# A change to a kernel

A Trainium2 kernel in raw Bass. Each change is traced through the code before it is run; then its result is given, and at the end why.

## The inputs

From the reference program:

~~~python
D_MODEL = 1024
BATCH = 1
SEQ = 256
DEPTH = 2
DEC_BATCH = 8
DEC_SEQ = 1
PAST_LEN = 256
PAGE_SIZE = 128
F32 = jnp.float32
EPS = 1e-6
POOL_WIDTH = D_MODEL // 4
POOL_GROUPS = 4
POOL_GROUP_WIDTH = POOL_WIDTH // POOL_GROUPS
POOL_WINDOWS = (2, 4, 8, 16)
POOL_PREV = max(POOL_WINDOWS) - 1
DIFF_HEADS = 4
DIFF_HEAD_DIM = D_MODEL // 16
DIFF_V_DIM = 2 * DIFF_HEAD_DIM
QK_WIDTH = DIFF_HEADS * 2 * DIFF_HEAD_DIM
ATTN_WIDTH = DIFF_HEADS * DIFF_V_DIM
Q_BLOCK = 128
SSM_WIDTH = D_MODEL // 4
SSM_GROUP_CH = 16
SSM_GROUPS = SSM_WIDTH // SSM_GROUP_CH
SSM_STATE = 64
DT_MIN = 0.001
DT_MAX = 0.1
IN_WIDTH = POOL_WIDTH + 2 * QK_WIDTH + ATTN_WIDTH + SSM_WIDTH
MIX_WIDTH = POOL_WIDTH + ATTN_WIDTH + SSM_WIDTH
NUM_BUCKETS = 32
MAX_EXACT = NUM_BUCKETS // 2
MAX_DISTANCE = 128
N_EXPERTS = 64
TOP_K = 8
N_EXPERT_GROUPS = 8
TOPK_GROUPS = 4
D_EXPERT = D_MODEL // 4
D_SHARED = D_EXPERT
ROUTED_SCALE = 2.5
kernel_name = 'hybrid_pool_diffattn_s5_moe_step'
~~~

The reference program's inputs, by name, type and shape:

~~~text
x_prompt: float32 [1, 256, 1024]
x_sample: float32 [8, 1, 1024]
cache_k: float32 [21, 2, 128, 4, 128]
cache_v: float32 [21, 2, 128, 4, 128]
state_pool: float32 [8, 2, 15, 256]
state_ssm_re: float32 [8, 2, 16, 64]
state_ssm_im: float32 [8, 2, 16, 64]
page_table: int32 [8, 2]
c_prompt: float32 [1, 1024]
c_sample: float32 [8, 1024]
rel_bias: float32 [32, 4]
w_ada: float32 [2, 1024, 6144]
b_ada: float32 [2, 6144]
norm1_g: float32 [2, 1024]
norm2_g: float32 [2, 1024]
final_g: float32 [1024]
w_in: float32 [2, 1024, 2048]
w_out: float32 [2, 1024, 1024]
pool_w: float32 [2, 4, 64, 64]
pool_scale: float32 [2, 256]
lam_q1: float32 [2, 64]
lam_k1: float32 [2, 64]
lam_q2: float32 [2, 64]
lam_k2: float32 [2, 64]
subln_g: float32 [2, 128]
ssm_a_re: float32 [2, 16, 64]
ssm_a_im: float32 [2, 16, 64]
ssm_log_dt: float32 [2, 16]
ssm_b_re: float32 [2, 16, 64, 16]
ssm_b_im: float32 [2, 16, 64, 16]
ssm_c_re: float32 [2, 16, 16, 64]
ssm_c_im: float32 [2, 16, 16, 64]
ssm_d: float32 [2, 256]
glu_w: float32 [2, 256, 256]
glu_b: float32 [2, 256]
router_w: float32 [2, 1024, 64]
router_bias: float32 [2, 64]
exp_w_gate: float32 [2, 64, 1024, 256]
exp_w_up: float32 [2, 64, 1024, 256]
exp_w_down: float32 [2, 64, 256, 1024]
shared_w_gate: float32 [2, 1024, 256]
shared_w_up: float32 [2, 1024, 256]
shared_w_down: float32 [2, 256, 1024]
~~~

## The kernel

This version passes the check below. Parts that the changes do not touch are left out, as marked.

~~~python
import math
import numpy as np
import concourse.bass as bass
from concourse import mybir
F32 = mybir.dt.float32
I32 = mybir.dt.int32
U32 = mybir.dt.uint32
ACT = mybir.ActivationFunctionType
ALU = mybir.AluOpType
AX = mybir.AxisListType
P = 128
D = 1024
KD = D // P
DEPTH = 2
NP_ = 256
NS = 8
T = NP_ + NS
NC = 1 + NS
EPS = 1e-6
POOL_W, HEADS, HD, VD = 256, 4, 64, 128
# ... lines 21 to 25 left out
ORDER = [C_U, C_U + 1, *range(C_U)]
SG, SN, SCH = 16, 64, 16
SC = SG * SN // P
# ... lines 29 to 31 left out
NE, TOPK, NG, TOPG = 64, 8, 8, 4
PG = NE // NG
assert TOPK == 8 and PG == 8
SCALE_R = 2.5
SEG = 2048
ADA_SEGS, IN_SEGS, OUT_SEGS = 6 * D // 256, IN_W // 256, D // 256
# ... lines 38 to 48 left out
NARROW_FILLS = NARROW_SHARED + 1
assert WIDE_FILLS % 2 == 0 and NARROW_FILLS % 2 == 0
B = 64
# ... lines 52 to 67 stand in the diff
TOP = 16384
PAD = 4096
assert BLOCKS * B < TOP and T * TOPK < PAD
# ... lines 71 to 88 left out
K_ONE = K_LAM + 2 * DEPTH
K_BEFORE = K_ONE + P
K_FIRST = K_BEFORE + P
# ... lines 92 to 99 stand in the diff
    c[:, K_ID:K_ID + P] = np.eye(P)
    t = np.arange(NP_)
    for half in range(4):
        rows = slice(64 * (half % 2), 64 * (half % 2) + 64)
        cols = slice(K_INV + NP_ * (half // 2), K_INV + NP_ * (half // 2) + NP_)
# ... lines 105 to 127 left out
    c[:, K_FIRST:K_FIRST + NE] = TOP - B * e
    c[:, K_SPARE:K_SPARE + NE] = B * (NE - 1 - e)
    token = P * np.arange(3)[None, :, None] + i[:, None, None]
# ... lines 131 to 137 stand in the diff
class Signal:
    def __init__(self, sem, per_layer, first=0):
        self.sem, self.per_layer, self.first = sem, per_layer, first
    def by(self, layer, k):
        return layer * self.per_layer + self.first + k
# ... lines 143 to 146 left out
        self.eng, self.sem, self.made = eng, sem, 0
# ... lines 148 to 155 left out
def program(nc, a, out):
# ... lines 157 to 164 left out
    def placed(name, of, first, shape, dt):
        return nc.alloc_sbuf_tensor_at(name, shape, dt, offset=places[of] + 4 * first)
    def sem(name):
        return keep(nc.semaphore(name))
    def sig(name, per_layer):
        return Signal(sem(name), per_layer)
    cst = sb("cst", [P, K_END])
# ... lines 172 to 180 left out
    cosT = sb("cosT", [P, SC, NP_])
    oT = sb("oT", [P, HEADS, T])
    rowsP = sb("rowsP", [P, 4, 512])
    biasT = sb("biasT", [P, HEADS, NP_])
    biasS = sb("biasS", [ROWS, PAST + 1])
    scratch = sb("scratch", [P, 4224])
# ... lines 187 to 195 left out
    cT = sb("cT", [P, 2, 2, P])
# ... lines 197 to 207 left out
    rowsS = sb("rowsS", [NS, 14 * P])
# ... lines 209 to 221 left out
    stS = sb("stS", [P, 2, NS, SC])
# ... lines 223 to 229 left out
    ps = keep(nc.psum_tensor("ps", [P, 8, 512], F32))
    skew = nc.dram_tensor("skew", (HEADS * P * BUCKET_COLS,), F32, kind="Internal").ap()
    hrows = nc.dram_tensor("hrows", (T, D), F32, kind="Internal").ap()
    yrows_k = nc.dram_tensor("yrows_k", (T * TOPK, D), F32, kind="Internal").ap()
# ... lines 234 to 255 left out
    rot = scratch[:, 0:3072].rearrange("p (a j t) -> p a j t", a=6, j=2)
    hs = scratch[:, 3072:3072 + 4 * T].rearrange("p (r j t) -> p r j t", r=2, j=2)
    yv = scratch[:, 3072:3072 + 2 * T].rearrange("p (a t) -> p a t", a=2)
    zv = scratch[:, 3072 + 2 * T:3072 + 4 * T].rearrange("p (a t) -> p a t", a=2)
    gv = yv
    bb = scratch[:, 3072:3328].rearrange("p (r k c) -> p r k c", r=2, k=SC)
    crow2 = scratch[:, 3328:3840].rearrange("p (r t n) -> p r t n", r=2, t=2)
    pe64 = mixT[0:ROWS, 2:5, :].rearrange("p k t -> p (k t)")[:, 0:PAST + 1]
    comb = mixT[0:ROWS, 2:5, :].rearrange("p k t -> p (k t)")[:, 2 * T:2 * T + NS * HEADS]
    selb = oT[0:NS, :, :].rearrange("p a b -> p (a b)")[:, 0:NS * P].rearrange("p (b q) -> p b q", b=NS)
    relbs = placed("relbs", "mixT", HEADS * P, [32, NS, HEADS, 2], F32)
# ... lines 267 to 270 left out
    act_sh = scratch[:, 0:2 * T].rearrange("p (f t) -> p f t", f=2)
    scT = scratch[0:NE, 2 * T:3 * T]
    PICK = 3 * T
    pick_b = scratch[:, PICK:PICK + 3 * TOPK * BLOCKS].rearrange("p (t k b) -> p t k b", t=3, k=TOPK)
    ROW = PICK + 3 * TOPK * BLOCKS
    pick_a = [scratch[:, ROW:ROW + TOPK * B].rearrange("p (k r) -> p k r", k=TOPK),
              *(placed(f"pick_a{n}", "oT", TOPK * B * n, [P, TOPK, B], F32) for n in range(2))]
    order = placed("order", "bbT", 0, [P, 3, NE], F32)
    spare_upto = placed("spare_upto", "bbT", 3 * NE, [P, NE], F32)[:, :]
    spare_e = placed("spare_e", "bbT", 4 * NE, [P, SPARE], F32)[:, :]
# ... lines 281 to 299 stand in the diff
    gflat = placed("gflat", "qk", NS, [NS * TOPK, 1], F32)
    shared_p = rowsP[:, :, :].rearrange("p a b -> p (a b)").rearrange("p (c t) -> p c t", c=KD)
    shared_s = i0t[:, 0]
    ysum = [placed("ysum0", "cosT", 0, [P, D], F32), placed("ysum1", "rowsP", D, [P, D], F32)]
    ysam = placed("ysam", "rowsP", 0, [NS * TOPK, D], F32)
    ypart_at = [("narrow", 0), ("narrow", SEG), ("vbuf", 0), ("vbuf", SEG), ("mixT", 0), ("hT", 0), ("kbuf", 0), ("sinT", 0)]
    ypart = [[placed(f"ypart{t}{g}", *ypart_at[2 * g + t], [P, 2, D], F32) for g in range(4)] for t in range(2)]
    cflat = cosT[:, :, :].rearrange("p a b -> p (a b)")
# ... lines 308 to 312 left out
    idx_f = cflat[:, 592:592 + BLOCKS]
# ... lines 314 to 409 left out
    out_last_used = sig("out_last_used", 1)
    raw_loaded = [sig(f"raw_loaded{r}", 32 * len(MAIN_RAW[r])) for r in range(NRAW)]
    down_loaded = [sig(f"down_loaded{r}", 16 * len(MAIN_DOWN[r])) for r in range(NDOWN)]
# ... lines 413 to 427 stand in the diff
    moe_turned = sig("moe_turned", KD)
    x_ready = sig("x_ready", 1)
    cache_stored = sem("cache_stored")
# ... lines 431 to 436 left out
    def raw_at_step(layer, n):
        if STEPS[n] >= NE:
            o = SPARE_STEPS.index(n)
            return spare_raw[o % 2].sem, spare_raw[o % 2].by(layer, 32 * (o // 2 + 1))
        return raw_loaded[n % NRAW].sem, raw_loaded[n % NRAW].by(layer, 32 * (MAIN_RAW[n % NRAW].index(n) + 1))
    def down_at_step(layer, n):
        if STEPS[n] >= NE:
            o = SPARE_STEPS.index(n)
            return spare_down[o % 2].sem, spare_down[o % 2].by(layer, 16 * (o // 2 + 1))
# ... lines 446 to 453 stand in the diff
    def modrow_at(q):
        if q < ADA_FIRST:
            return modrow[:, q % 2, :]
        return rowsP[:, 2 + q % 2, :] if q in ADA_IN else modrow_late[:, q % 4, :]
# ... lines 458 to 461 left out
    def first_parameters(eng, layer, part=None):
# ... lines 463 to 480 left out
    def mid_parameters(eng, layer, part=None):
# ... lines 482 to 495 left out
    def late_parameters(eng, layer, part=None):
# ... lines 497 to 514 left out
    def _(sp):
# ... lines 516 to 532 left out
        def wide_fill(layer, f):
            ada, win = a["w_ada"][layer], a["w_in"][layer]
            wait_wide(layer, f)
            for j in range(2):
                if f == 0:
                    sp.dma_start(seg(wide[:, 0, j]), columns(win, ORDER[2 * j] // 2)).then_inc(wide_loaded[0], 16)
                elif f < WIDE_IN:
                    first = ORDER[4 * f] * P
# ... lines 541 to 568 left out
        for layer in range(DEPTH):
# ... lines 570 to 589 left out
            for j, name in enumerate(("shared_w_gate", "shared_w_up")):
                sp.dma_start(seg(wide[:, 1, j]), a[name][layer].rearrange("(k p) n -> p k n", p=P)).then_inc(wide_loaded[1], 16)
            def gate_up(n):
                b = STEPS[n]
                if n == 0:
                    sp.wait_ge(attn_mixed.sem, attn_mixed.by(layer, HEADS))
                elif n == 1:
                    sp.wait_ge(ada_late.sem, ada_late.by(layer, WIDE_ADA - ADA_FIRST))
                    sp.wait_ge(ssm_mixed.sem, ssm_mixed.by(layer, 1))
                elif n == 2:
                    sp.wait_ge(out_first_used.sem, out_first_used.by(layer, 1))
                elif n == 3:
                    sp.wait_ge(hrows_stored.sem, hrows_stored.by(layer, 48))
# ... lines 603 to 609 stand in the diff
            def down(n):
                b = STEPS[n]
                if n == 0:
                    sp.wait_ge(out_last_used.sem, out_last_used.by(layer, 1))
                elif n == 1:
                    sp.wait_ge(out_made.sem, out_made.by(layer, KD))
                elif n == 2:
                    sp.wait_ge(sh_down.sem, sh_down.by(layer, KD))
# ... lines 618 to 624 stand in the diff
            for n in range(NSTEP + 2):
                if n < NSTEP and STEPS[n] < NE:
                    gate_up(n)
# ... lines 628 to 631 left out
                if n >= 2 and STEPS[n - 2] < NE:
                    down(n - 2)
                if n == PARAMS_STEP and layer + 1 < DEPTH:
                    sp.wait_ge(params_free, layer + 1)
                    sp.wait_ge(cache_stored, layer + 2)
                if n >= PARAMS_STEP and layer + 1 < DEPTH:
                    two = range(2 * (n - PARAMS_STEP), 2 * (n - PARAMS_STEP) + 2)
                    first_parameters(sp, layer + 1, two)
                    mid_parameters(sp, layer + 1, [m - N_FIRST for m in two])
# ... lines 641 to 647 stand in the diff
            ytok_k = yrows_k.rearrange("(t k) n -> t k n", k=TOPK)
            sp.dma_start(ysam[:, :], yrows_k[TOPK * NP_:TOPK * T, :]).then_inc(ysam_loaded.sem, 16)
            for g in range(4):
# ... lines 651 to 655 left out
        yrows = projT[:, :, :].rearrange("p a b -> p (a b)")[:, 0:3 * D].rearrange("p (a b) -> p a b", a=3)
# ... lines 657 to 662 left out
    def _(pool):
# ... lines 664 to 673 left out
        gp.memset(placed("rowsS_all", "rowsS", 0, [P, 14 * P], F32)[:, :], 0.0)
# ... lines 675 to 688 left out
        for layer in range(DEPTH):
# ... lines 690 to 705 left out
            for n, w in enumerate(WINDOWS):
# ... lines 707 to 709 left out
                rows_, c = slice(64 * (n % 2), 64 * (n % 2) + 64), n // 2
# ... lines 711 to 732 left out
            for n, name in enumerate(("k_prompt", "v_prompt")):
                o = out[name].rearrange("b l s h d -> b l s (h d)")
                for t in range(2):
                    store(o[0, layer, P * t:P * t + P, :], rowsP[:, 2 * n + t, :])
            store(out["pool_prompt"][0, layer], poolrow[:, :])
            store(out["k_sample"].rearrange("b l s h d -> l b (s h d)")[layer], rowsS[:, 512:1024])
            store(out["v_sample"].rearrange("b l s h d -> l b (s h d)")[layer], rowsS[:, 1024:1536])
            ps_o = out["pool_sample"].rearrange("b l t c -> l b t c")
            store(ps_o[layer, :, PREV - 1, :], rowsS[:, 1536:1792])
# ... lines 742 to 745 left out
            for r, name in enumerate(("ssm_re_prompt", "ssm_im_prompt")):
                store(out[name][0, layer].rearrange("(k g) n -> k (g n)", g=2), strow[SC * r:SC * r + SC, 0, :])
            for r, name in enumerate(("ssm_re_sample", "ssm_im_sample")):
# ... lines 749 to 757 left out
                load(hrows_stored.sem, hrows[P * t:P * t + n, :], htok[0:n, t, :])
            def gather(n):
                b = STEPS[n]
# ... lines 761 to 772 stand in the diff
                pool.indirect_dma_start(dst, None, a[name].rearrange(v, p=P),
                                        bass.IndirectOffsetOnAxis(ap=idx_w[:, o:o + 1], axis=0),
                                        bounds_check=P * NE * (layer + 1) - 1, oob_is_err=False).then_inc(loaded[place % 2].sem, 16)
            pool.wait_ge(rows_ready.sem, rows_ready.by(layer, 1))
            pool.wait_ge(hrows_stored.sem, hrows_stored.by(layer, 48))
            for n in range(4):
                gather(n)
            assert STEPS[2] >= NE
            pool.wait_ge(spare_ready.sem, spare_ready.by(layer, 1))
# ... lines 782 to 812 stand in the diff
        mm = nc.tensor.matmul
        def turn(dst, src, n):
            return nc.tensor.transpose(dst, src, ident[0:n, 0:n])
        def times_one(dst, src, n):
            return mm(dst, src, ident[0:n, 0:n], start=True, stop=True)
        pe.wait_ge(start_loaded, 16 * 8)
        for k in range(KD):
            if k >= 4:
                pe.wait_ge(x_part.sem, k - 3)
            for t in range(3):
                n = P if t < 2 else NS
                ins = turn(ps[:, k % 4, P * t:P * t + n], xrows[0:n, t, P * k:P * k + P], n)
            ins.then_inc(start_ready, 1)
        pe.wait_ge(start_vector, 1)
        for h in range(HEADS):
            mm(ps[:, 4 + h, 0:PAST + 1], relbw[:, h, :], cst[0:32, K_BKT:K_BKT + PAST + 1],
# ... lines 829 to 831 left out
        for k in range(KD):
            turn(ps[:, 0, NC * k:NC * k + NC], xrows[0:NC, 3, P * k:P * k + P], NC)
        turn(ps[:, 1, 0:KD], poolrow[0:KD, 0:P], KD)
        mm(ps[0:ROWS, 2, 0:PAST + 1], relbs[:, :, :, :].rearrange("p a b c -> p (a b c)"),
           cst[0:32, K_BKT:K_BKT + PAST + 1], start=True, stop=True).then_inc(start_ready, 1)
        def warm(bank, n):
            for _ in range(n):
                mm(ps[:, bank, 0:NP_], ones, cst[:, 0:NP_], start=True, stop=True, skip_group_check=True)
# ... lines 840 to 865 left out
        def ada_turn(layer, q, bank, first):
            pe.wait_ge(ada_copied.sem, ada_copied.by(layer, q + 1))
            rows_ = modrow_at(q)
# ... lines 869 to 882 left out
        def turn_first(layer):
            pe.wait_ge(params_first.sem, params_first.by(layer, 16 * N_FIRST))
            turn(ps[:, 7, 0:R_ALL], prow[:, :], R_ALL).then_inc(rows_turned.sem, 1)
        def turn_mid(layer, bank):
            pe.wait_ge(params_mid.sem, params_mid.by(layer, 16 * N_MID))
            pe.wait_ge(rows_copied.sem, rows_copied.by(layer, 1))
            turn(ps[:, bank, 0:P], hrow[:, :], P).then_inc(rows_turned.sem, 1)
# ... lines 890 to 899 left out
        for layer in range(DEPTH):
            def W(s, k=1):
                pe.wait_ge(s.sem, s.by(layer, k))
            warm(5, 7 if layer > 0 else 4)
            def drive(p):
                if p >= 1:
                    W(bu_used, p)
                for j in range(2):
                    c = 2 * p + j
                    rows_ = slice(32 * (c % 4), 32 * (c % 4) + 32)
# ... lines 910 to 923 left out
            def read_out(p):
                W(hs_ready, p + 1)
                for j in range(2):
                    c = 2 * p + j
                    cols = slice(32 * (c % 4), 32 * (c % 4) + 32)
                    for r in range(2):
                        ins = mm(ps[cols, 4 + c // 4, 0:T], cT[:, r, c // 4, cols], hs[:, r, j, :],
                                 start=r == 0, stop=r == 1, skip_group_check=True,
                                 tile_position=(0, 32 * (c % 4)))
                ins.then_inc(y_made.sem, 1)
            def mix_pool(c):
# ... lines 935 to 940 left out
                mm(ps[:, 7, 0:T], poolw[:, c, :], pooled[:, c, :], start=True, stop=True).then_inc(pool_made.sem, 1)
# ... lines 942 to 949 left out
            for i, c in enumerate(ORDER):
# ... lines 951 to 955 left out
                if f == 0:
                    w, first = wide[:, 0, i // 2 % 2].rearrange("p (k n) -> p k n", k=KD), P * (i % 2)
                else:
                    w, first = wide[:, f % 2, :, :].rearrange("p j (k n) -> p (j k) n", k=KD // 2), P * (i % 4)
# ... lines 960 to 1030 left out
            turn(ps[:, 6, P:2 * P], stS[:, :, :, :].rearrange("p a b c -> p (a b c)"), P).then_inc(st_turned.sem, 1)
# ... lines 1032 to 1060 left out
            def scores(n):
# ... lines 1062 to 1065 left out
                for m in range(2):
                    rows_ = slice(HD * m, HD * m + HD)
# ... lines 1068 to 1080 left out
            mm(ps[0:NS, 7, 64:96], aps[:, :], comb[:, :], start=True, stop=True).then_inc(dec_weights.sem, 1)
            scores(2)
            def decode_values(b):
# ... lines 1084 to 1088 left out
                if b == NS - 1:
                    ins = mm(ps[0:32, 5, :], wself[:, :], rowsS[:, 1024:1536], start=False, stop=True, skip_group_check=True,
                             tile_position=(0, 0))
# ... lines 1092 to 1159 left out
            for h in range(HEADS):
                ins = mm(ps[32 * h:32 * h + 32, 4, 0:T], ones[:, 0:32], osq[:, h, :], start=True, stop=True,
                         skip_group_check=True, tile_position=(0, 32 * h))
# ... lines 1163 to 1168 left out
            for h in range(HEADS):
                mm(ps[:, SPREAD_BANK[h], 0:T], ones[32 * h:32 * h + 1, :], oroot[32 * h:32 * h + 1, :], start=True, stop=True,
                   skip_group_check=True, tile_position=(32 * h, 0)).then_inc(o_spread.sem, 1)
# ... lines 1172 to 1201 left out
            for f in range(4):
# ... lines 1203 to 1207 left out
                if f == 0:
                    W(chosen_ready)
                    before = cst[:, K_BEFORE:K_BEFORE + P]
                    for t in range(4):
                        dst = ps[:, 6, NE * t:NE * t + NE]
                        for u in range(min(t, 2) + 1):
                            ins = mm(dst, before if u == t else ones, chosen[:, u, :], start=u == 0, stop=u == t, skip_group_check=True)
                        if t == 3:
                            ins = mm(dst, ones[0:NS, :], chosen[0:NS, 2, :], start=False, stop=True, skip_group_check=True)
                    ins.then_inc(places_made.sem, 1)
            for t in range(3):
                n = P if t < 2 else NS
                W(picks_ready, t + 1)
                for k in range(TOPK):
                    for h in range(2):
                        ins = mm(ps[64 * h:64 * h + 64, 6, 256:256 + BLOCKS], pick_a[t][0:n, k, :], pick_b[0:n, t, k, :],
                                 start=t + k == 0, stop=(t, k) == (2, TOPK - 1), skip_group_check=True, tile_position=(0, 64 * h))
# ... lines 1225 to 1229 left out
            for c in range(KD):
                if c >= 3:
                    W(sh_copied, c - 2)
# ... lines 1233 to 1275 stand in the diff
            W(ysam_loaded, 16)
            W(gsel_ready)
            for c in range(KD):
                ins = mm(ps[:, c, NP_:T], ysam[:, P * c:P * c + P], gsel[:, :], start=True, stop=True, skip_group_check=True)
# ... lines 1280 to 1284 left out
            for c in range(KD):
                turn(ps[:, c, 0:P], ysum[0][:, P * c:P * c + P], P)
            W(y_summed, 2)
            for c in range(KD):
                turn(ps[:, c, P:2 * P], ysum[1][:, P * c:P * c + P], P).then_inc(moe_turned.sem, 1)
# ... lines 1290 to 1294 left out
        for t in range(3):
            n = P if t < 2 else NS
            for g in range(2):
                for k in range(4):
                    ins = turn(ps[0:n, 1 + 2 * t + g, P * k:P * k + P], hT[:, 4 * g + k, P * t:P * t + n], P)
            ins.then_inc(last["turned"], 1)
    @block.scalar
    def _(se):
        act_ = nc.scalar.activation
# ... lines 1304 to 1307 left out
        act_(xrows[0:NC, 3, :], xrows[0:NC, 3, :], ACT.Silu).then_inc(start_silu, 1)
# ... lines 1309 to 1323 left out
        def prepare_exp(layer):
            se.wait_ge(rows_copied.sem, rows_copied.by(layer, 1))
            for h in range(2):
                rows_ = slice(SN * h, SN * h + SN)
# ... lines 1328 to 1340 left out
        def root(bank):
            act_(rstd[:, :], ps[:, bank, 0:T], ACT.Sqrt, bias=epsilon, scale=1.0 / D).then_inc(sd_ready.sem, 1)
        def shift(layer, first, c0):
            for k in range(KD):
                se.wait_ge(h_scaled.sem, h_scaled.by(layer, first + k + 1))
                act_(hT[:, k, 0:NP_], hT[:, k, 0:NP_], ACT.Identity, bias=modT[:, c0 + k, 0:1]).then_inc(h_ready.sem, 1)
        def sines(layer, p):
# ... lines 1348 to 1351 left out
            act_(cosT[:, 2 * p:2 * p + 2, :], a1, ACT.Sin, bias=quarter, scale=-1.0).then_inc(sines_ready.sem, 1)
# ... lines 1353 to 1363 left out
        for layer in range(DEPTH):
            def W(s, k=1):
                se.wait_ge(s.sem, s.by(layer, k))
# ... lines 1367 to 1448 left out
            def copy_values(h):
                W(pv_made, h + 1)
                act_(oT[:, h, 0:NP_], ps[:, 4, 0:NP_], ACT.Copy).then_inc(pv_copied.sem, 1)
# ... lines 1452 to 1478 left out
            act_(osq[:, :, NP_:T], oT[:, :, NP_:T], ACT.Square).then_inc(o_squared.sem, 1)
# ... lines 1480 to 1498 left out
            act_(act_sh[:, :, :], ps[:, 0:2, 0:T], ACT.Silu).then_inc(sh_silu.sem, 1)
            se.wait_ge(cache_stored, layer + 2)
            for c in range(KD):
                W(sh_down, c + 1)
                bank = (4, 5, 7)[c % 3]
# ... lines 1504 to 1518 stand in the diff
                    ada_copy(layer + 1, q, q % 2)
            square(x_part, squares_1, layer + 1)
        se.wait_ge(sumsq.sem, sumsq.by(DEPTH, 1))
        root(0)
        yrows = projT[:, :, :].rearrange("p a b -> p (a b)")[:, 0:3 * D].rearrange("p (a b) -> p a b", a=3)
# ... lines 1524 to 1529 left out
    def _(dve):
        v = nc.vector
        ts, tt, stt, cp = v.tensor_scalar, v.tensor_tensor, v.scalar_tensor_tensor, v.tensor_copy
# ... lines 1533 to 1536 left out
        cp(relbw[:, :, :], relb[:, :].unsqueeze(2).to_broadcast([32, HEADS, P]))
        for m in range(2):
            ins = cp(relbs[:, :, :, m], relb[:, :].unsqueeze(1).to_broadcast([32, NS, HEADS]))
        ins.then_inc(start_vector, 1)
        for k in range(KD):
            dve.wait_ge(start_ready, k + 1)
            cp(xT[:, k, :], ps[:, k % 4, 0:T]).then_inc(x_part.sem, 1)
# ... lines 1544 to 1569 left out
        def prepare_first(layer):
            dve.wait_ge(rows_turned.sem, rows_turned.by(layer, 1))
            cp(pT[:, :], ps[:, 7, 0:R_ALL]).then_inc(rows_copied.sem, 1)
# ... lines 1573 to 1587 left out
        def prepare_angle(layer):
# ... lines 1589 to 1597 left out
            ts(S(4), S(4), -3.1415925, 3.1415925, ALU.max, ALU.min).then_inc(angle_ready.sem, 1)
# ... lines 1599 to 1651 left out
        def angles(layer, p):
# ... lines 1653 to 1667 left out
            ts(a0, a0, -3.1415925, 3.1415925, ALU.max, ALU.min).then_inc(angle_ready.sem, 1)
# ... lines 1669 to 1675 left out
        for layer in range(DEPTH):
            def W(s, k=1):
                dve.wait_ge(s.sem, s.by(layer, k))
# ... lines 1679 to 1730 left out
            def pool_samples():
# ... lines 1732 to 1735 left out
                for n, w in enumerate(WINDOWS):
                    rows_, c = slice(64 * (n % 2), 64 * (n % 2) + 64), n // 2
                    ins = v.tensor_reduce(pooled[rows_, c, NP_:T], ueS[rows_, c, :, PREV + 1 - w:], AX.X, ALU.add)
                chain(ins)
                for n, w in enumerate(WINDOWS):
                    rows_, c = slice(64 * (n % 2), 64 * (n % 2) + 64), n // 2
# ... lines 1742 to 1807 left out
            ts(sm[0:ROWS, 9:10], sm[0:ROWS, 8:9], -1.0, None, ALU.mult).then_inc(dec_max.sem, 1)
# ... lines 1809 to 1822 left out
            for n in range(2 * HEADS):
# ... lines 1824 to 1826 left out
                if n == 6:
                    W(dec_o_turned)
                    for h in range(HEADS):
                        ins = cp(oT[:, h, NP_:T], ps[:, 5, 32 * h:32 * h + 32].rearrange("p (b h) -> p h b", h=HEADS)[:, h, :])
# ... lines 1831 to 1840 left out
            for h in range(HEADS):
                W(o_spread, h + 1)
                stt(mixT[:, 2 + h, :], ps[:, SPREAD_BANK[h], 0:T], sm[:, 7:8], oT[:, h, :], ALU.mult, ALU.mult)\
# ... lines 1844 to 1848 left out
                chain(stt(xT[:, c, 0:NP_], ps[:, OUT_BANK[c % 4], 0:NP_], g[:, 0:1], xT[:, c, 0:NP_], ALU.mult, ALU.add))
                tt(xT[:, c, NP_:T], xT[:, c, NP_:T], sm[:, 32 + 8 * (c % 2):40 + 8 * (c % 2)], ALU.add).then_inc(out_added.sem, 1)
# ... lines 1851 to 1867 stand in the diff
            W(mod_ready, 3)
            W(scores_turned)
            v.memset(chosen[:, 2, :], 0.0)
            cp(scr[:, 0:2, :], ps[:, 6, 0:2 * NE].rearrange("p (t e) -> p t e", t=2))
            chain(cp(scr[0:NS, 2, :], ps[0:NS, 6, 2 * NE:3 * NE]))
# ... lines 1873 to 1878 left out
            low = cst[:, K_LOW:K_LOW + NG * NG].rearrange("p (i j) -> p i j", i=NG)
# ... lines 1880 to 1890 left out
            chain(ts(rank[:, :, :], rank[:, :, :], float(TOPG), NEG, ALU.is_ge, ALU.mult))
# ... lines 1892 to 1900 left out
            ts(chosen[0:NS, 2, :], masked[0:NS, 2, :], 2 * NEG, None, ALU.is_le).then_inc(chosen_ready.sem, 1)
# ... lines 1902 to 1920 left out
            chain(ts(o8, t8[:, :, :], -1.0, float(TOP), ALU.mult, ALU.add))
            chain(ts(b8, o8, 1.0 / B, -(B - 1) / (2 * B), ALU.mult, ALU.add))
            chain(ts(b8, b8, ROUND, ROUND, ALU.add, ALU.subtract))
            chain(stt(p8, b8, -float(B), o8, ALU.mult, ALU.add))
            iota = cst[:, K_T:K_T + P]
            dst8 = cst[:, K_DST:K_DST + 3 * TOPK].rearrange("p (t k) -> p t k", t=3)
            for t in range(3):
                n = P if t < 2 else NS
                tt(pick_a[t][0:n, :, :], iota[0:n, 0:B].unsqueeze(1).to_broadcast([n, TOPK, B]),
                   p8[0:n, t, :].unsqueeze(2).to_broadcast([n, TOPK, B]), ALU.is_equal)
                chain(tt(pick_b[0:n, t], iota[0:n, 0:BLOCKS].unsqueeze(1).to_broadcast([n, TOPK, BLOCKS]),
                         b8[0:n, t, :].unsqueeze(2).to_broadcast([n, TOPK, BLOCKS]), ALU.is_equal))
                tt(pick_b[0:n, t], pick_b[0:n, t], dst8[0:n, t, :].unsqueeze(2).to_broadcast([n, TOPK, BLOCKS]), ALU.mult)\
# ... lines 1934 to 1938 left out
            table = ps[:, 6, 256:256 + BLOCKS]
            chain(ts(idx_f, table, 1.0 / TOPK, PAD / TOPK - 0.4375, ALU.mult, ALU.add))
            chain(ts(idx_f, idx_f, ROUND, ROUND, ALU.add, ALU.subtract))
# ... lines 1942 to 1960 stand in the diff
            def gates(t):
                if t < 0:
                    dve.wait_ge(cache_stored, layer + 2)
                    chain(ts(kept, order[:, :, :], 0.0, None, ALU.is_gt))
                    chain(tt(scr[:, :, :], scr[:, :, :], kept, ALU.mult))
                    chain(v.tensor_reduce(gsum[:, :], scr[:, :, :], AX.X, ALU.add))
                    chain(ts(gsum[:, :], gsum[:, :], 1e-30, None, ALU.max))
                    chain(v.reciprocal(gsum[:, :], gsum[:, :]))
                    for u in range(3):
                        ins = ts(scr[:, u, :], scr[:, u, :], gsum[:, u:u + 1], SCALE_R, ALU.mult, ALU.mult)
                    chain(ins)
                    return
                chain(tt(gate_of, order[:, t, :].unsqueeze(1).to_broadcast([P, TOPK, NE]),
                         t8[:, t, :].unsqueeze(2).to_broadcast([P, TOPK, NE]), ALU.is_equal))
                chain(tt(gate_of, gate_of, scr[:, t, :].unsqueeze(1).to_broadcast([P, TOPK, NE]), ALU.mult))
                ins = v.tensor_reduce(gk[:, t, :], gate_of, AX.X, ALU.add)
                if t == 2:
# ... lines 1978 to 2012 stand in the diff
                for t in range(2):
                    W(y_loaded[g][t], 16)
                    for k in (2 * g, 2 * g + 1):
                        part, gate = ypart[t][g][:, k % 2, :], gk[:, t, k:k + 1]
                        if k == 0:
                            link = ts(ysum[t][:, :], part, gate, None, ALU.mult)
# ... lines 2019 to 2021 left out
                        if k < TOPK - 1:
# ... lines 2023 to 2054 left out
    arrays, ins = {}, {}
# ... lines 2056 to 2058 left out
        ins[name] = nc.dram_tensor(f"in_{name}", x.shape, mybir.dt.from_np(x.dtype), kind="ExternalInput").ap()
# ... lines 2060 to 2063 left out
~~~

## The check

Each version is built for the chip and then run in the instruction-level simulator with its race detector on. The run must end, and the outputs must be finite and agree with the reference within bounds. A version can fail by a data race, a semaphore race, a deadlock, NaN or inf, wrong values, a read of memory that it has not written, or a refusal by the build. The simulator fills memory that was never written with NaN and refuses most reads of bytes that still belong to an earlier tile.

## Change 1, to the kernel above

~~~diff
--- before.py
+++ after.py
@@ -52,16 +52,17 @@
 SPARE = T * TOPK // (B + 1)
 BLOCKS = NE + SPARE
 assert NE // 2 == SPARE == 32
-SPARE_AT = [(int(f"{s:05b}"[::-1], 2) + 4) % SPARE for s in range(SPARE)]
+SPARE_AT = [8 * (o % 4) + (o // 4 + 4) % 8 for o in range(SPARE)]
 STEPS = [b for e in range(NE) for b in ([e, NE + SPARE_AT.index(e // 2)] if e % 2 == 1 else [e])]
 assert sorted(STEPS) == list(range(BLOCKS))
 NSTEP = len(STEPS)
-NRAW, NDOWN, NX, NY = 5, 4, 8, 4
+NPAIR = NSTEP // 2
+NRAW, NDOWN, NX, NT, NY = 5, 4, 8, 4, 2
 STEP_OF_RAW = [max(range(r, NSTEP, NRAW)) for r in range(NRAW)]
 assert STEP_OF_RAW[2] < STEP_OF_RAW[4] < NSTEP - 1
 EARLY_RAW = [1, 2, 3, 4]
 OUT_BANK, SPREAD_BANK = [5, 7, 0, 1], [2, 3, 4, 6]
-PARAMS_STEP, PREP_STEP = 16, 40
+PARAMS_STEP, PREP = 16, 20
 MAIN_RAW = [[n for n in range(r, NSTEP, NRAW) if STEPS[n] < NE] for r in range(NRAW)]
 SPARE_STEPS = [n for n in range(NSTEP) if STEPS[n] >= NE]
 MAIN_DOWN = [[n for n in range(r, NSTEP, NDOWN) if STEPS[n] < NE] for r in range(NDOWN)]
@@ -92,8 +93,7 @@
 K_SPARE = K_FIRST + NE
 K_DST = K_SPARE + NE
 K_ROW = K_DST + 3 * TOPK
-K_Y = K_ROW + DEPTH
-K_SUM = K_Y + 1
+K_SUM = K_ROW + DEPTH
 K_END = K_SUM + 32
 def shape_constants():
     c = np.zeros((P, K_END), np.float32)
@@ -131,7 +131,6 @@
     c[:, K_DST:K_DST + 3 * TOPK] = (TOPK * token + np.arange(TOPK) - PAD).reshape(P, -1)
     for l in range(DEPTH):
         c[:, K_ROW + l] = P * NE * l + i
-    c[:, K_Y] = 2 * PAD + i // 64
     for q in range(4):
         c[32 * q + np.arange(32), K_SUM + np.arange(32)] = 1.0
     return c
@@ -281,19 +280,21 @@
     kept = placed("kept", "rowsS", 0, [P, 3, NE], F32)[:, :, :]
     gate_of = placed("gate_of", "rowsS", 3 * NE, [P, TOPK, NE], F32)[:, :, :]
     spare_is = scratch[:, PICK:PICK + SPARE * NE].rearrange("p (o e) -> p o e", o=SPARE)
-    silu, act, actT = (scratch[:, PICK + 256 * n:PICK + 256 * n + 256].rearrange("p (n f) -> p n f", n=2) for n in range(3))
+    silu = scratch[:, PICK:PICK + 256]
+    act, actT = (scratch[:, PICK + 256 * n:PICK + 256 * n + 256].rearrange("p (j f) -> p j f", j=2) for n in (1, 2))
     raw_at = [("vbuf", 0), ("kbuf", 0), ("wide", 0), ("projT", 0), ("wide", 2 * SEG)]
     raw = [placed(f"raw{n}", of, first, [P, 2, SEG], F32) for n, (of, first) in enumerate(raw_at)]
     down_at = [("narrow", 0), ("mixT", 0), ("narrow", SEG), ("hT", 0)]
     dn = [placed(f"dn{n}", of, first, [P, 2, D], F32) for n, (of, first) in enumerate(down_at)]
-    xg = [placed(f"xg{n}", "cosT", 512 * n, [P, 512], F32) if n < 4 else
-          placed(f"xg{n}", "scratch", PICK + 768 + 512 * (n - 4), [P, 512], F32) if n < 6 else
-          placed(f"xg{n}", "rowsS", (TOPK + 3) * NE + 512 * (n - 6), [P, 512], F32) for n in range(NX)]
-    xTs = [placed(f"xTs{n}", "oT", 512 * n, [P, KD, 2, 32], F32) for n in range(2)]
-    ytok = [placed(f"ytok{n}", "rowsP", 512 * n, [P, 512], F32) for n in range(NY)]
+    xg_at = [*(("cosT", 512 * n) for n in range(4)), ("scratch", PICK + 768), ("rowsS", (TOPK + 3) * NE),
+             ("rowsS", (TOPK + 3) * NE + 512), ("scratch", 0)]
+    xg = [placed(f"xg{n}", of, first, [P, 512], F32) for n, (of, first) in enumerate(xg_at)]
+    xTs_at = [("oT", 0), ("oT", 512), ("cT", 0), ("scratch", PICK + 1280)]
+    xTs = [placed(f"xTs{n}", of, first, [P, KD, 2, 32], F32) for n, (of, first) in enumerate(xTs_at)]
+    ytok = [placed(f"ytok{n}", "rowsP", D * n, [P, D], F32) for n in range(NY)]
     htok = placed("htok", "projT", 0, [P, 3, D], F32)
     idx_x = placed("idx_x", "decS", 0, [P, BLOCKS], U32)
-    idx_y = placed("idx_y", "stS", 0, [P, BLOCKS], U32)
+    idx_y = placed("idx_y", "stS", 0, [P, NPAIR], U32)[:, :]
     idx_w = placed("idx_w", "prodm", 0, [P, SPARE], U32)
     gk = placed("gk", "prodm", SPARE, [P, 3, TOPK], F32)
     gsel = placed("gsel", "qk", 0, [NS * TOPK, NS], F32)
@@ -413,15 +414,15 @@
     spare_raw = [sig(f"spare_raw{r}", 32 * SPARE // 2) for r in range(2)]
     spare_down = [sig(f"spare_down{r}", 16 * SPARE // 2) for r in range(2)]
     x_gathered = [sig(f"x_gathered{r}", 16 * NSTEP // NX) for r in range(NX)]
-    y_scattered = [sig(f"y_scattered{r}", 16 * NSTEP // NY) for r in range(NY)]
+    y_scattered = [sig(f"y_scattered{r}", 32 * NPAIR // NY) for r in range(NY)]
     x_turned = sig("x_turned", NSTEP)
-    gu_made = sig("gu_made", NSTEP)
-    silu_ready = sig("silu_ready", NSTEP)
-    act_ready = sig("act_ready", NSTEP)
-    act_turned = sig("act_turned", NSTEP)
-    actT_ready = sig("actT_ready", NSTEP)
-    down_made = sig("down_made", NSTEP)
-    y_copied = sig("y_copied", NSTEP)
+    gu_made = sig("gu_made", NPAIR)
+    silu_ready = sig("silu_ready", NPAIR)
+    act_ready = sig("act_ready", NPAIR)
+    act_turned = sig("act_turned", NPAIR)
+    actT_ready = sig("actT_ready", NPAIR)
+    down_made = sig("down_made", NPAIR)
+    y_copied = sig("y_copied", NPAIR)
     y_loaded = [[sig(f"y_loaded{g}_{t}", 16) for t in range(2)] for g in range(4)]
     ysam_loaded = sig("ysam_loaded", 16)
     y_summed = sig("y_summed", 2)
@@ -446,8 +447,8 @@
         return down_loaded[n % NDOWN].sem, down_loaded[n % NDOWN].by(layer, 16 * (MAIN_DOWN[n % NDOWN].index(n) + 1))
     def gathered_at(layer, n):
         return x_gathered[n % NX].sem, x_gathered[n % NX].by(layer, 16 * (n // NX + 1))
-    def scattered_at(layer, n):
-        return y_scattered[n % NY].sem, y_scattered[n % NY].by(layer, 16 * (n // NY + 1))
+    def scattered_at(layer, m):
+        return y_scattered[m % NY].sem, y_scattered[m % NY].by(layer, 16 * (m // NY + 1))
     block = keep(nc.Block())
     def early_at(layer, q):
         return narrow if (layer, q) == (0, 2) else raw[EARLY_RAW[q]]
@@ -603,7 +604,7 @@
                 elif n == 4:
                     sp.wait_ge(sh_made.sem, sh_made.by(layer, 2))
                 else:
-                    sp.wait_ge(gu_made.sem, gu_made.by(layer, n - NRAW + 1))
+                    sp.wait_ge(gu_made.sem, gu_made.by(layer, (n - NRAW) // 2 + 1))
                 for j, name in enumerate(("exp_w_gate", "exp_w_up")):
                     sp.dma_start(raw[n % NRAW][:, j], a[name][layer, b].rearrange("(p k) n -> p (k n)", p=P))\
                         .then_inc(raw_loaded[n % NRAW].sem, 16)
@@ -618,7 +619,7 @@
                 elif n == 3:
                     sp.wait_ge(sh_made.sem, sh_made.by(layer, 2))
                 else:
-                    sp.wait_ge(down_made.sem, down_made.by(layer, n - NDOWN + 1))
+                    sp.wait_ge(down_made.sem, down_made.by(layer, (n - NDOWN) // 2 + 1))
                 sp.dma_start(dn[n % NDOWN][:, :, :].rearrange("p j n -> p (j n)"),
                              a["exp_w_down"][layer, b].rearrange("(p j) n -> p (j n)", p=P))\
                     .then_inc(down_loaded[n % NDOWN].sem, 16)
@@ -641,7 +642,7 @@
                     late_parameters(sp, layer + 1, [m - N_FIRST - N_MID for m in two])
             if layer + 1 < DEPTH:
                 for q in range(ADA_FIRST):
-                    sp.wait_ge(gu_made.sem, gu_made.by(layer, STEP_OF_RAW[EARLY_RAW[q]] + 1))
+                    sp.wait_ge(gu_made.sem, gu_made.by(layer, STEP_OF_RAW[EARLY_RAW[q]] // 2 + 1))
                     early_ada(layer + 1, q)
             for r in range(NY):
                 sp.wait_ge(y_scattered[r].sem, y_scattered[r].by(layer + 1, 0))
@@ -761,12 +762,10 @@
                 pool.indirect_dma_start(xg[n % NX][:, :], None, hrows.rearrange("t (h d) -> (t h) d", h=2),
                                         bass.IndirectOffsetOnAxis(ap=idx_x[:, b:b + 1], axis=0),
                                         bounds_check=2 * T - 1, oob_is_err=False).then_inc(x_gathered[n % NX].sem, 16)
-            def scatter(n):
-                b = STEPS[n]
-                pool.wait_ge(y_copied.sem, y_copied.by(layer, n + 1))
-                pool.indirect_dma_start(yrows_k.rearrange("t (h d) -> (t h) d", h=2),
-                                        bass.IndirectOffsetOnAxis(ap=idx_y[:, b:b + 1], axis=0), ytok[n % NY][:, :], None,
-                                        bounds_check=2 * T * TOPK - 1, oob_is_err=False).then_inc(y_scattered[n % NY].sem, 16)
+            def scatter(m):
+                pool.wait_ge(y_copied.sem, y_copied.by(layer, m + 1))
+                pool.indirect_dma_start(yrows_k, bass.IndirectOffsetOnAxis(ap=idx_y[:, m:m + 1], axis=0), ytok[m % NY][:, :], None,
+                                        bounds_check=T * TOPK - 1, oob_is_err=False).then_inc(y_scattered[m % NY].sem, 16)
             def spare_weights(name, dst, n, loaded):
                 o, place = STEPS[n] - NE, SPARE_STEPS.index(n)
                 v = "l e (p k) n -> (l e p) (k n)"
@@ -782,31 +781,33 @@
             pool.wait_ge(out_first_used.sem, out_first_used.by(layer, 1))
             for j, name in enumerate(("exp_w_gate", "exp_w_up")):
                 spare_weights(name, raw[2][:, j], 2, spare_raw)
-            for n in range(4, NX):
+            for n in range(4, NX - 1):
                 gather(n)
             pool.wait_ge(sh_down.sem, sh_down.by(layer, KD))
+            gather(NX - 1)
             spare_weights("exp_w_down", dn[2][:, :, :].rearrange("p j n -> p (j n)"), 2, spare_down)
-            for n in range(NSTEP):
-                if n + NX < NSTEP:
-                    pool.wait_ge(x_turned.sem, x_turned.by(layer, n + 1))
-                    gather(n + NX)
-                m = n + NRAW
-                if m < NSTEP and STEPS[m] >= NE:
-                    pool.wait_ge(gu_made.sem, gu_made.by(layer, n + 1))
-                    for j, name in enumerate(("exp_w_gate", "exp_w_up")):
-                        spare_weights(name, raw[m % NRAW][:, j], m, spare_raw)
-                if n == 8:
+            for m in range(NPAIR):
+                for n in (2 * m, 2 * m + 1):
+                    if n + NX < NSTEP:
+                        pool.wait_ge(x_turned.sem, x_turned.by(layer, n + 1))
+                        gather(n + NX)
+                for n in (2 * m + NRAW, 2 * m + NRAW + 1):
+                    if n < NSTEP and STEPS[n] >= NE:
+                        pool.wait_ge(gu_made.sem, gu_made.by(layer, m + 1))
+                        for j, name in enumerate(("exp_w_gate", "exp_w_up")):
+                            spare_weights(name, raw[n % NRAW][:, j], n, spare_raw)
+                if m == 6:
                     pool.wait_ge(gk_ready.sem, gk_ready.by(layer, 1))
                     load(sgate_moved.sem, sgate, gk[0:NS, 2, :])
-                if n == 32:
+                if m == 16:
                     pool.wait_ge(sgate_moved.sem, sgate_moved.by(layer, 16))
                     load(sgate_moved.sem, gflat[:, :], sgate.rearrange("b (k one) -> (b k) one", one=1))
-                if n >= 1:
-                    scatter(n - 1)
-                m = n - 1 + NDOWN
-                if n >= 1 and m < NSTEP and STEPS[m] >= NE:
-                    spare_weights("exp_w_down", dn[m % NDOWN][:, :, :].rearrange("p j n -> p (j n)"), m, spare_down)
-            scatter(NSTEP - 1)
+                if m >= 1:
+                    scatter(m - 1)
+                    for n in (2 * m - 2 + NDOWN, 2 * m - 1 + NDOWN):
+                        if n < NSTEP and STEPS[n] >= NE:
+                            spare_weights("exp_w_down", dn[n % NDOWN][:, :, :].rearrange("p j n -> p (j n)"), n, spare_down)
+            scatter(NPAIR - 1)
         pool.wait_ge(stores, DEPTH * layer_stores.per_layer)
     @block.tensor
     def _(pe):
@@ -1233,43 +1234,50 @@
                 for k in range(2):
                     ins = mm(ps[:, (4, 5, 7)[c % 3], 0:T], w[:, k, P * c:P * c + P], act_sh[:, k, :], start=k == 0, stop=k == 1)
                 ins.then_inc(sh_down.sem, 1)
-            def gate_up(n):
-                W(x_turned, n + 1)
-                pe.wait_ge(*raw_at_step(layer, n))
-                w = raw[n % NRAW][:, :, :].rearrange("p j (k q s) -> p k s j q", k=KD, s=2)
+            def gate_up(m):
+                W(x_turned, 2 * m + 2)
+                for n in (2 * m, 2 * m + 1):
+                    pe.wait_ge(*raw_at_step(layer, n))
                 for k in range(KD):
                     for h in range(2):
-                        ins = mm(ps[64 * h:64 * h + 64, 2 + n % 2, 0:256], xTs[n % 2][:, k, :, :].rearrange("p u i -> p (u i)"),
-                                 w[:, k, h], start=k == 0, stop=k == KD - 1, skip_group_check=True, tile_position=(0, 64 * h))
+                        n = 2 * m + h
+                        w = raw[n % NRAW][:, :, :].rearrange("p j (k n) -> p k j n", k=KD)
+                        ins = mm(ps[64 * h:64 * h + 64, 2 + m % 2, :], xTs[n % NT][:, k, :, :].rearrange("p u i -> p (u i)"),
+                                 w[:, k], start=k == 0, stop=k == KD - 1, skip_group_check=True, tile_position=(0, 64 * h))
                 ins.then_inc(gu_made.sem, 1)
-            def down(n):
-                W(actT_ready, n + 1)
-                pe.wait_ge(*down_at_step(layer, n))
-                if n >= 2:
-                    W(y_copied, n - 1)
+            def down(m):
+                W(actT_ready, m + 1)
+                for n in (2 * m, 2 * m + 1):
+                    pe.wait_ge(*down_at_step(layer, n))
+                if m >= 2:
+                    W(y_copied, m - 1)
                 else:
                     W(sh_copied, KD)
+                for c in range(2):
+                    for j in range(2):
+                        for h in range(2):
+                            ins = mm(ps[64 * h:64 * h + 64, 5 * (m % 2) + c, :], actT[:, j, 64 * h:64 * h + 64],
+                                     dn[(2 * m + h) % NDOWN][:, j, 512 * c:512 * c + 512], start=j == 0, stop=j == 1,
+                                     skip_group_check=True, tile_position=(0, 64 * h))
+                ins.then_inc(down_made.sem, 1)
+            def turn_act(m):
+                W(act_ready, m + 1)
                 for j in range(2):
-                    for h in range(2):
-                        ins = mm(ps[64 * h:64 * h + 64, 5 + n % 2, :], actT[:, n % 2, 64 * j:64 * j + 64],
-                                 dn[n % NDOWN][:, j, 512 * h:512 * h + 512], start=j == 0, stop=j == 1,
-                                 skip_group_check=True, tile_position=(0, 64 * h))
-                ins.then_inc(down_made.sem, 1)
-            def turn_act(n):
-                W(act_ready, n + 1)
-                turn(ps[:, 4, 0:P], act[:, n % 2, :], P).then_inc(act_turned.sem, 1)
-            for n in range(NSTEP):
-                gate_up(n)
-                if n >= 1:
-                    down(n - 1)
-                turn_act(n)
-                if n == PREP_STEP and layer + 1 < DEPTH:
+                    ins = turn(ps[:, 4, P * j:P * j + P], act[:, j, :], P)
+                ins.then_inc(act_turned.sem, 1)
+            for m in range(NPAIR):
+                gate_up(m)
+                if m >= 1:
+                    down(m - 1)
+                turn_act(m)
+                if m == PREP and layer + 1 < DEPTH:
                     turn_first(layer + 1)
-                if n == PREP_STEP + 3 and layer + 1 < DEPTH:
+                if m == PREP + 3 and layer + 1 < DEPTH:
                     turn_mid(layer + 1, 7)
-                if n == PREP_STEP + 6 and layer + 1 < DEPTH:
+                if m == PREP + 6 and layer + 1 < DEPTH:
                     turn_late(layer + 1)
-            down(NSTEP - 1)
+            down(NPAIR - 1)
+            W(y_copied, NPAIR - 1)
             if layer + 1 < DEPTH:
                 ada_early(layer + 1)
                 pe.wait_ge(mod_ready.sem, mod_ready.by(layer + 1, 1))
@@ -1504,15 +1512,15 @@
                 act_(shared_p[:, c, :], ps[:, bank, 0:NP_], ACT.Copy, scale=modT[:, 40 + c, 0:1])
                 act_(shared_s[:, c, :], ps[:, bank, NP_:T], ACT.Copy).then_inc(sh_copied.sem, 1)
             W(spare_ready)
-            for n in range(NSTEP):
-                W(gu_made, n + 1)
-                act_(silu[:, n % 2, :], ps[:, 2 + n % 2, 0:128], ACT.Silu).then_inc(silu_ready.sem, 1)
-                if layer + 1 < DEPTH and n == PREP_STEP + 2:
+            for m in range(NPAIR):
+                W(gu_made, m + 1)
+                act_(silu, ps[:, 2 + m % 2, 0:256], ACT.Silu).then_inc(silu_ready.sem, 1)
+                if layer + 1 < DEPTH and m == PREP + 2:
                     prepare_exp(layer + 1)
-                elif layer + 1 < DEPTH and n == PREP_STEP + 4:
+                elif layer + 1 < DEPTH and m == PREP + 4:
                     prepare_more(layer + 1)
                     prepare_sin(layer + 1)
-                elif layer + 1 < DEPTH and n == PREP_STEP + 9:
+                elif layer + 1 < DEPTH and m == PREP + 9:
                     prepare_lam(layer + 1)
             if layer + 1 < DEPTH:
                 for q in range(ADA_FIRST):
@@ -1851,17 +1859,18 @@
             W(out_added, KD)
             norm_root(layer, 2)
             norm_scale(scA[:, 1], modT[:, 24:32, :], h_scaled.sem)
-            def activate(n):
-                W(silu_ready, n + 1)
-                tt(act[:, n % 2, :], silu[:, n % 2, :], ps[:, 2 + n % 2, 128:256], ALU.mult).then_inc(act_ready.sem, 1)
-            def copy_y(n):
-                W(down_made, n + 1)
-                if n >= NY:
-                    dve.wait_ge(*scattered_at(layer, n - NY))
-                cp(ytok[n % NY][:, :], ps[:, 5 + n % 2, :]).then_inc(y_copied.sem, 1)
-            def copy_actT(n):
-                W(act_turned, n + 1)
-                cp(actT[:, n % 2, :], ps[:, 4, 0:P]).then_inc(actT_ready.sem, 1)
+            def activate(m):
+                W(silu_ready, m + 1)
+                tt(act, silu.rearrange("p (q j) -> p j q", j=2), ps[:, 2 + m % 2, 256:512].rearrange("p (q j) -> p j q", j=2), ALU.mult)\
+                    .then_inc(act_ready.sem, 1)
+            def copy_y(m):
+                W(down_made, m + 1)
+                if m >= NY:
+                    dve.wait_ge(*scattered_at(layer, m - NY))
+                cp(ytok[m % NY][:, :].rearrange("p (c n) -> p c n", c=2), ps[:, 5 * (m % 2):5 * (m % 2) + 2, :]).then_inc(y_copied.sem, 1)
+            def copy_actT(m):
+                W(act_turned, m + 1)
+                cp(actT, ps[:, 4, 0:256].rearrange("p (j r) -> p j r", j=2)).then_inc(actT_ready.sem, 1)
             W(ada_late, WIDE_ADA - ADA_FIRST)
             tt(modT[:, 40:48, :], modT[:, 40:48, :],
                pT[:, R_BADA + 40:R_BADA + 48].unsqueeze(2).to_broadcast([P, 8, NC]), ALU.add).then_inc(mod_ready.sem, 1)
@@ -1942,19 +1951,29 @@
             for q in range(4):
                 ins = ts(idx_x[32 * q:32 * q + 32, :], idx_f[32 * (q // 2):32 * (q // 2) + 32, :], 2.0, float(q % 2), ALU.mult, ALU.add)
             ins.then_inc(rows_ready.sem, 1)
-            ts(idx_y[:, :], table, 2.0, cst[:, K_Y:K_Y + 1], ALU.mult, ALU.add)
             chain(tt(spare_is, spare_upto.unsqueeze(1).to_broadcast([P, SPARE, NE]),
                      iota[:, 0:SPARE].unsqueeze(2).to_broadcast([P, SPARE, NE]), ALU.is_le))
             chain(v.tensor_reduce(spare_e, spare_is, AX.X, ALU.add))
             ts(idx_w[:, :], spare_e, float(P), cst[:, K_ROW + layer:K_ROW + layer + 1], ALU.mult, ALU.add)\
                 .then_inc(spare_ready.sem, 1)
+            y_mains = idx_y.rearrange("p (g y) -> p g y", y=3)
+            y_spares = idx_y.rearrange("p (b x y) -> p b x y", x=4, y=3)
+            mains = table[:, 0:NE].rearrange("p (g i) -> p g i", i=4)
+            spare = table[:, NE:BLOCKS].rearrange("p (u x z b) -> p b u x z", u=2, x=2, z=2)
+            for i, (h, y) in enumerate(((0, 0), (1, 0), (1, 1), (0, 2))):
+                rows_ = slice(64 * h, 64 * h + 64)
+                ts(y_mains[rows_, :, y], mains[rows_, :, i], float(PAD), None, ALU.add)
+            for h in range(2):
+                rows_ = slice(64 * h, 64 * h + 64)
+                for u in range(2):
+                    ts(y_spares[rows_, :, 2 - 2 * u:4 - 2 * u, 1 + h], spare[rows_, :, u, :, h], float(PAD), None, ALU.add)
             def turn_x(n):
                 dve.wait_ge(*gathered_at(layer, n))
-                if n >= 2:
-                    W(gu_made, n - 1)
+                if n >= NT:
+                    W(gu_made, (n - NT) // 2 + 1)
                 for u in range(2):
                     for e in range(2):
-                        ins = v.transpose(xTs[n % 2][64 * e:64 * e + 64, :, u, :],
+                        ins = v.transpose(xTs[n % NT][64 * e:64 * e + 64, :, u, :],
                                           xg[n % NX][64 * u:64 * u + 64, 256 * e:256 * e + 256].rearrange("p (k j) -> p k j", k=KD))
                 ins.then_inc(x_turned.sem, 1)
             links = [None, None]
@@ -1978,35 +1997,36 @@
                     ins.then_inc(gk_ready.sem, 1)
                 else:
                     chain(ins)
-            for n in range(2):
+            for n in range(NT):
                 turn_x(n)
-            for n in range(NSTEP):
-                activate(n)
-                if n >= 1:
-                    copy_y(n - 1)
-                copy_actT(n)
-                if n + 2 < NSTEP:
-                    turn_x(n + 2)
-                if n == 0:
+            for m in range(NPAIR):
+                activate(m)
+                if m >= 1:
+                    copy_y(m - 1)
+                copy_actT(m)
+                for n in (2 * m + NT, 2 * m + NT + 1):
+                    if n < NSTEP:
+                        turn_x(n)
+                if m == 0:
                     W(sh_copied, KD)
                     tt(xT[:, :, 0:NP_], xT[:, :, 0:NP_], shared_p, ALU.add).then_inc(sh_added.sem, 1)
                     chain(tt(shared_s, shared_s, modT[:, 40:48, 1:NC], ALU.mult))
                     tt(xT[:, :, NP_:T], xT[:, :, NP_:T], shared_s, ALU.add)
-                if 1 <= n <= 4:
-                    gates(n - 2)
-                if layer + 1 < DEPTH and n == PREP_STEP + 1:
+                if 1 <= m <= 4:
+                    gates(m - 2)
+                if layer + 1 < DEPTH and m == PREP + 1:
                     prepare_first(layer + 1)
-                elif layer + 1 < DEPTH and n == PREP_STEP + 3:
+                elif layer + 1 < DEPTH and m == PREP + 3:
                     prepare_angle(layer + 1)
-                elif layer + 1 < DEPTH and n == PREP_STEP + 5:
+                elif layer + 1 < DEPTH and m == PREP + 5:
                     prepare_mid(layer + 1)
-                elif layer + 1 < DEPTH and n == PREP_STEP + 7:
+                elif layer + 1 < DEPTH and m == PREP + 7:
                     prepare_bc(layer + 1)
-                elif layer + 1 < DEPTH and n == PREP_STEP + 8:
+                elif layer + 1 < DEPTH and m == PREP + 8:
                     prepare_late(layer + 1)
-                elif layer + 1 < DEPTH and n == PREP_STEP + 10:
+                elif layer + 1 < DEPTH and m == PREP + 10:
                     prepare_lam(layer + 1)
-            copy_y(NSTEP - 1)
+            copy_y(NPAIR - 1)
             W(sgate_moved, 32)
             ts(gsel[:, :], cst[0:NS * TOPK, K_AB:K_AB + NS], gflat[:, :], None, ALU.mult).then_inc(gsel_ready.sem, 1)
             for g in range(TOPK // 2):
~~~

### Trace

1. The hunks, in order.
- Constants: `SPARE_AT` is a new permutation; `NPAIR = 48`, `NX = 8`, `NT = 4`, `NY = 2`, `PREP = 20`. `K_Y` is dropped.
- Buffers: `silu`, `act`, `actT` single-buffered; `xg[7]` at `scratch` 0; `xTs` has four slots (`oT` twice, `cT`, `scratch`); `ytok` has two [P, D] slots in `rowsP`; `idx_y` is [P, 48].
- Semaphores: `y_scattered` per layer becomes `32 * NPAIR // NY`; the expert signals count pairs; `scattered_at` takes a pair.
- SP: `gu_made` and `down_made` waits halve; the end-of-layer `y_scattered` wait is unchanged.
- Pool: whole-row scatter per pair, `gather(7)` after `sh_down`, pair loop.
- PE: `gate_up` into bank 2 or 3 over 512 columns, `down` into banks 0,1 or 5,6, two transposes into bank 4, new `W(y_copied, NPAIR - 1)`.
- ACT: one silu of 256 columns per pair.
- DVE: `activate`, `copy_y`, `copy_actT`, index building, `turn_x` and the loop.

2. Does the block order match the scatter table? For s = e//2, `SPARE_AT.index(s)` is 4*((s+4)%8) + s//8. Thus `STEPS[2]` = 64+16 = 80, and the assert holds. Six steps with g fixed are 4g, 4g+1, spare(2g), 4g+2, 4g+3, spare(2g+1). As pairs, the mains are at (h,y) = (0,0), (1,0), (1,1), (0,2), which is the tuple in the code. The spares are at (0,1) and (1,2), matching `1 + h`. With g = 4b+x, spare s = 8b+2x+h has o = 16+4h+b at x=0, 24+4h+b at x=1, 4h+b at x=2, and 8+4h+b at x=3. The code's u=1 fills x 0:2 and u=0 fills 2:4, with z=h. They agree. All 48 columns are written on both halves.

3. Are the row numbers right? `K_DST` holds 8*token + k - PAD, and `float(PAD)` restores it. An empty row yields 4096, above the bound 2111, and is skipped. The table was made in both 64-partition halves, so half h sees its own row r. The writes to `idx_y` precede `copy_y(0)` on the Vector queue, and scatter waits on `y_copied`; closed.

4. Expert arithmetic. `w[:, k]` is [P, 2, 256]: gate at columns 0:256, up at 256:512, exactly one bank. `activate` takes column 2q+j to `act[:, j, q]`, with one PSUM input. The transposes give `actT[q, j, row]`. `dn` is laid out `(p j) n`, so hidden row 2p+j meets `actT[:, j]`. The two halves h write partitions 0:64 and 64:128, separate quadrants. The Trainium skill's PSUM page makes `first_mm` clear per bank and quadrant, so interleaved groups in one bank are independent here. Each group has its own two quadrants; closed.

5. Can single buffers be overwritten early? Silu m waits `gu_made` m+1. PE issues `gate_up(m)` after `turn_act(m-1)`, which waited `act_ready` m, so `activate(m-1)` has read `silu`. `act` is rewritten after `copy_actT(m-1)`, which waited `act_turned`. `actT` is rewritten after `act_turned` m+1, behind `down(m-1)` in PE order, and the Trainium skill's TensorE page says matmuls complete in program order. All three close. Banks 2/3 are reused under the same chain.

6. Down banks. `down(0)` writes banks 0,1. The shared gate results there are consumed before `activate(0)`, and `down(0)` waits `actT_ready` 1. `down(1)` writes banks 5,6, behind DVE's table reads. `down(2)` waits `W(y_copied, 1)`. The last pair 47 is odd, in banks 5,6; pair 46 used 0,1, and `W(y_copied, 47)` guards those before `ada_early`, whose ACT copies pass `q % 2`. The bank of `turn_late` is left out, so nothing rests on it.

7. Placements. `silu` 792..1048, `act` ..1304, `actT` ..1560, `xg[4]` 1560..2072, and `xTs[3]` 2072..2584 do not overlap. `xg[7]` at 0..512 overlays `act_sh` (0..528); `gather(7)` follows the wait on `sh_down` KD, the last reader. `xg[5]`, `xg[6]` cover `rowsS` 704..1728, within 1792. `xTs[2]` fills `cT`, exactly 512 words. If a prepare function for the next layer wrote `cT`, slot 2 would be lost, but its writers are left out. `ytok[0]` is first written at DVE m=1, after `shared_p` was read at m=0.

8. Do the loop waits progress? `turn_x(4)` waits `gu_made` 1, and `gate_up(1)` needs only steps 2,3, turned before the loop. Raw slot: step 5 replaces step 0, wait `gu_made` 1; step 10 replaces 5 of pair 2, wait 3. Pool m=0 loads spare step 5 after `gu_made` 1. Step 6 on SP waits (6-5)//2+1 = 1. `dn` step 4 waits `down_made` 1; step 95 waits 46, since step 91 is in pair 45. At Pool m=6 `gk_ready` was already given at DVE m=4. At m=47 no further gather is issued, and `scatter(46)` then `scatter(47)` follow `y_copied` 47 and 48. The loop itself finishes in layer 0.

9. What does `y_scattered` reach? `scatter(m)` issues a single DMA with `.then_inc(y_scattered[m % NY].sem, 16)`. With 48 pairs and two slots, each slot takes 24 scatters: 24*16 = 384. `copy_y` waits `16 * (m // NY + 1)`: for m-NY = 0 that is 16, for 45 it is 16*23 = 368. These are met in layer 0.
The signal is declared `sig(..., 32 * NPAIR // NY)` = 32*48/2 = 768. Is there a second increment that makes 32 right? The old form was 16*96/4 = 384 with a 16 increment. The new scatter is one DMA, not two, and the loop calls it once per m >= 1, plus the final call. No other printed line increments these semaphores.

10. Following it: after the steps, SP runs `sp.wait_ge(y_scattered[r].sem, y_scattered[r].by(layer + 1, 0))`. In layer 0, `by(1, 0)` = 1*768 + 0 = 768, while the semaphore ends at 384. SP would get its other 384 only from layer 1's scatters. It never issues the `ysam` load or the `ypart` loads. PE stops at `W(ysam_loaded, 16)`, and DVE at `W(y_loaded[g][t], 16)`. Layer 1's experts need `x` from that sum, so no scatter can come. This is a circular stop on every schedule.

11. Weighing. Index layout, bank reuse and buffer reuse close on printed lines. The `cT` overlay and the bank of `turn_late` stay open and are only possible faults. The per-layer count of 768 against 384 delivered is certain and stops layer 0 before its output sum. The forecast is a hang at SP's wait on `y_scattered[0]`.

Verdict before the run: it deadlocks (chance of passing: 3 in 100).

### Result

The version deadlocked.

~~~text
DeadlockException: Deadlock detected!
simulate(): machine quiescent with 21 timeline(s) still parked — deadlock:
  core 0 I-11243: parked on SemWait { wait: SyncWait { sync_type: semaphore, id: 234, ant_name: Some("y_loaded0_0"), wait_mode: sem_ge_imm, wait_value: Some(16), wait_reg: None }, receive_overhead_ns: 7 }
  core 0 I-2222: parked on SemWait { wait: SyncWait { sync_type: semaphore, id: 245, ant_name: Some("x_ready"), wait_mode: sem_ge_imm, wait_value: Some(2), wait_reg: None }, receive_overhead_ns: 8 }
  core 0 I-553: parked on SemWait { wait: SyncWait { sync_type: semaphore, id: 224, ant_name: Some("y_scattered0"), wait_mode: sem_ge_imm, wait_value: Some(768), wait_reg: None }, receive_overhead_ns: 0 }
  core 0 I-5972: parked on SemWait { wait: SyncWait { sync_type: semaphore, id: 134, ant_name: Some("mod_ready"), wait_mode: sem_ge_imm, wait_value: Some(4), wait_reg: None }, receive_overhead_ns: 12 }
  core 0 I-9029: parked on SemWait { wait: SyncWait { sync_type: semaphore, id: 129, ant_name: Some("x_part"), wait_mode: sem_ge_imm, wait_value: Some(9), wait_reg: None }, receive_overhead_ns: 8 }
[cut]
~~~

## Trying a fix

Steps 9 and 10 found this fault: I-553 is parked on `y_scattered0` for 768, while 24 scatters of 16 supply 384 in layer 0. I-11243 on `y_loaded0_0` waits behind it. The declaration of `y_scattered` must count 16 per scatter.

~~~diff
--- before.py
+++ after.py
@@ -415,5 +415,5 @@
     spare_down = [sig(f"spare_down{r}", 16 * SPARE // 2) for r in range(2)]
     x_gathered = [sig(f"x_gathered{r}", 16 * NSTEP // NX) for r in range(NX)]
-    y_scattered = [sig(f"y_scattered{r}", 32 * NPAIR // NY) for r in range(NY)]
+    y_scattered = [sig(f"y_scattered{r}", 16 * NPAIR // NY) for r in range(NY)]
     x_turned = sig("x_turned", NSTEP)
     gu_made = sig("gu_made", NPAIR)
~~~

`y_scattered[r].by(1, 0)` becomes 384, which the 24 scatters of each slot reach, and layer 1's `copy_y` waits start at 400. `x_gathered` still closes at 192 for twelve gathers a slot. The risk is a fault hidden behind the hang: `xTs[2]` in `cT` and down banks 0,1 may meet left-out prepare code or `turn_late`. Layer 0's pair loop finished without a complaint, which favours a pass. Chance of passing: 84 in 100.

The patched version passed the check.

The run confirms that the declared count was the fault; it does not settle the chip, as the patched version was not run on one. The patch cures: the end-of-layer wait and layer 1's `copy_y` waits on `y_scattered` now match the scatters, and nothing of the pairing is given up. The risk named for `cT` and `turn_late` is a guess at left-out lines, and the pass shows no fault there in the simulator.

## Why change 1 failed

The deciding rule is arithmetic from the code: a signal's declared per-layer total must equal the increments issued on it in one layer, because a wait for `by(layer + 1, 0)` needs at least `layer + 1` times that total. Before the change the declaration and the deliveries agreed: 96 steps over four slots gave 16*96/4, and each slot got 24 scatters of 16. A chip would hang too, since nothing else printed raises this semaphore (not run on a chip).

The trace in hindsight. Step 9 decided it, and step 10 carried it to SP's wait, which the message confirms.

Step 10, "PE stops at `W(ysam_loaded, 16)`", is false: in layer 0 `pe.wait_ge(mod_ready.sem, mod_ready.by(layer + 1, 1))` stands before it, and the message shows a wait on `mod_ready` for 4, likely this one.

Step 8, "step 95 waits 46" on `down_made`, is false: step 95 is a spare, loaded by Pool in trip 46, behind `scatter(45)` and its `y_copied` 46.

Steps 6 and 7 left `turn_late`'s bank and the `cT` writers open, on left-out lines. The patched version keeps both placements and passed, so neither fails in the simulator; for a chip that settles nothing.

To carry over. When a change merges steps into pairs and alters how many DMAs feed a semaphore, recount increments per slot and layer against the declared per-layer total, and test the first wait that uses `by(layer + 1, 0)`.
